# A change to a kernel

A Trainium2 kernel in Tile. Each change is traced through the code before it is run; then its result is given, and at the end why.

## The inputs

From the reference program:

~~~python
D_MODEL = 1024
BATCH = 1
SEQ = 1024
DEPTH = 1
GRID_W = 64
CTX_LEN = 256
ATT_HEADS = 16
ATT_KV_HEADS = 4
ATT_HEAD_DIM = 64
ATT_GROUP = ATT_HEADS // ATT_KV_HEADS
WINDOW = 128
ATT_BLOCK = 128
ROPE_BASE = 10000.0
ATT_SCALE = ATT_HEAD_DIM ** -0.5
ML_HEADS = 4
ML_QK_DIM = 128
ML_V_DIM = 256
ML_CHUNK = 128
D_FF = 2816
CONV_W = 3
EPS = 1e-6
NEG_INF = -1e30
ATT_Q_W = ATT_HEADS * ATT_HEAD_DIM
ATT_KV_W = ATT_KV_HEADS * ATT_HEAD_DIM
ML_QK_W = ML_HEADS * ML_QK_DIM
ML_V_W = ML_HEADS * ML_V_DIM
ML_GATE_W = 2 * 2 * ML_HEADS
IN_SPLITS = (ATT_Q_W, ATT_KV_W, ATT_KV_W, ML_QK_W, ML_QK_W, ML_V_W, ML_V_W, ML_GATE_W, D_MODEL, D_MODEL)
IN_W = ATT_Q_W + 2 * ATT_KV_W + 2 * ML_QK_W + 2 * ML_V_W + ML_GATE_W + 2 * D_MODEL
kernel_name = "hybrid_mlstm_swa_dit_layer"
_drawn_inputs = setup_inputs
def setup_inputs(seed: int = 0) -> dict:
    key = jax.random.key(seed)
    ks = jax.random.split(key, 24)
    f32 = jnp.float32
    def nrm(k, shape, scale):
        return jax.random.normal(k, shape, f32) * scale
    gate_offset = jnp.array([0.0, 3.0], f32).reshape(1, 1, 2, 1)
    return {
        "x": nrm(ks[0], (BATCH, SEQ, D_MODEL), 1.0),
        "c": nrm(ks[1], (BATCH, D_MODEL), 1.0),
        "ctx": nrm(ks[2], (BATCH, CTX_LEN, D_MODEL), 1.0),
        "c_ctx": nrm(ks[3], (D_MODEL,), 1.0),
        "w_mod": nrm(ks[4], (DEPTH, D_MODEL, 6 * D_MODEL), 0.5 * D_MODEL ** -0.5),
        "b_mod": nrm(ks[5], (DEPTH, 6 * D_MODEL), 0.02),
        "norm1_w": 1.0 + nrm(ks[6], (DEPTH, D_MODEL), 0.02),
        "w_in": nrm(ks[7], (DEPTH, D_MODEL, IN_W), D_MODEL ** -0.5),
        "q_norm_w": 1.0 + nrm(ks[8], (DEPTH, ATT_HEAD_DIM), 0.02),
        "k_norm_w": 1.0 + nrm(ks[9], (DEPTH, ATT_HEAD_DIM), 0.02),
        "attn_sink": nrm(ks[10], (DEPTH, ATT_HEADS), 0.5),
        "ml_gate_b": gate_offset + nrm(ks[11], (DEPTH, 2, 2, ML_HEADS), 0.3),
        "ml_norm_w": 1.0 + nrm(ks[12], (DEPTH, ML_V_W), 0.02),
        "w_branch_att": nrm(ks[13], (DEPTH, ATT_Q_W, D_MODEL), ATT_Q_W ** -0.5),
        "w_branch_ml": nrm(ks[14], (DEPTH, ML_V_W, D_MODEL), ML_V_W ** -0.5),
        "w_out": nrm(ks[15], (DEPTH, D_MODEL, D_MODEL), D_MODEL ** -0.5),
        "norm2_w": 1.0 + nrm(ks[16], (DEPTH, D_MODEL), 0.02),
        "w_up": nrm(ks[17], (DEPTH, D_MODEL, 2 * D_FF), D_MODEL ** -0.5),
        "conv_w": nrm(ks[18], (DEPTH, CONV_W, 2 * D_FF), CONV_W ** -0.5),
        "conv_b": nrm(ks[19], (DEPTH, 2 * D_FF), 0.02),
        "w_down": nrm(ks[20], (DEPTH, D_FF, D_MODEL), D_FF ** -0.5),
    }
def setup_inputs(seed=0):
    import zlib
    import numpy as np
    out = dict(_drawn_inputs(seed))
    spreads = {}
    factors = {'ctx': 4.151,
     'b_mod': 2.872,
     'norm1_w': 8.0,
     'q_norm_w': 8.0,
     'k_norm_w': 8.0,
     'attn_sink': 8.0,
     'ml_norm_w': 33.067,
     'norm2_w': 8.0,
     'conv_b': 8.0}
    for name, (base, spread) in spreads.items():
        noise = np.random.default_rng([zlib.crc32(name.encode()), seed]).standard_normal(out[name].shape)
        drawn = base * np.exp(spread * noise) if base else spread * noise
        out[name] = jnp.asarray(drawn.astype(out[name].dtype))
    for name, factor in factors.items():
        out[name] = (out[name] * factor).astype(out[name].dtype)
    return out
~~~

## The kernel

This version passes the check below. Parts that the changes do not touch are left out, as marked.

~~~python
import math
from contextlib import ExitStack
import concourse.bass as bass
import concourse.tile as tile
from concourse import mybir
from concourse._compat import with_exitstack
F32 = mybir.dt.float32
F32R = mybir.dt.float32r
AF = mybir.ActivationFunctionType
ALU = mybir.AluOpType
AX = mybir.AxisListType
PSUM = bass.MemoryType.PSUM
DRAM = bass.MemoryType.DRAM
P = 128
D = 1024
L = 1024
NCTX = 256
NT = NCTX + L
KT = D // P
NB = L // P
NCB = NCTX // P
NBLK = NT // P
HD = 64
NKV = 4
GRP = 4
MLH = 4
DQK = 128
DV = 256
DVA = 258
# ... lines 30 to 35 left out
def copy_act(nc, out, in_, scale=1.0):
    nc.scalar.activation(out, in_, AF.Copy, scale=scale)
def split_from(nc, hi, lo, src, eng="v"):
    copy_act(nc, hi, src)
    (nc.vector if eng == "v" else nc.gpsimd).tensor_tensor(lo, src, hi.bitcast(F32), op=ALU.subtract)
class Weights:
    def __init__(self, nc, tc, ctx, width, bufs, raw_bufs, name):
        self.nc = nc
        self.W = width
        self.name = name
        self.n = 0
        self.rp = ctx.enter_context(tc.tile_pool(name=f"{name}_raw", bufs=raw_bufs, reuse_waits="tile"))
        self.hp = ctx.enter_context(tc.tile_pool(name=f"{name}_h", bufs=bufs, reuse_waits="tile"))
        self.lp = ctx.enter_context(tc.tile_pool(name=f"{name}_l", bufs=bufs, reuse_waits="tile"))
    def pair(self, src, n, mul=None):
# ... lines 51 to 53 left out
        raw = self.rp.tile([P, 2, self.W], F32, tag="raw", name=f"{self.name}r{i}")[:, :, :n]
# ... lines 55 to 58 left out
        lo = self.lp.tile([P, 2, self.W], F32R, tag="l", name=f"{self.name}l{i}")[:, :, :n]
        split_from(nc, h, lo, raw)
        return h, lo
    def load(self, src, n):
        out = []
        for k2 in range(KT // 2):
            h, lo = self.pair(src[:, 2 * k2 : 2 * k2 + 2, :], n)
            for j in range(2):
                out.append((h[:, j], lo[:, j]))
        return out
def mm3(nc, ps, lhs, rhs, ls, rs, start=True, stop=True):
    n = len(lhs)
    for i in range(n):
        lh, ll = lhs[i]
        rh, rl = rhs[i]
        nc.tensor.matmul(ps, lh[:, ls], rh[:, rs], start=start and i == 0, stop=False)
        nc.tensor.matmul(ps, lh[:, ls], rl[:, rs], start=False, stop=False)
        nc.tensor.matmul(ps, ll[:, ls], rh[:, rs], start=False, stop=stop and i == n - 1)
def sl(a, n):
    return slice(a, a + n)
@with_exitstack
def layer_kernel(ctx: ExitStack, tc: tile.TileContext, A: dict, out: bass.AP, dbg=None):
    nc = tc.nc
    dbg = dbg or {}
    cp = ctx.enter_context(tc.tile_pool(name="cp", bufs=1, reuse_waits="tile"))
    dr = ctx.enter_context(tc.tile_pool(name="dr", bufs=1, space=DRAM, reuse_waits="tile"))
    ident = cp.tile([P, P], F32, name="ident")
# ... lines 86 to 88 left out
    attT_d = dr.tile([2, D, L], F32, name="attT_d")
    mlT_d = dr.tile([D, L], F32, name="mlT_d")
    sga_d = dr.tile([D, L], F32, name="sga_d")
    sgm_d = dr.tile([D, L], F32, name="sgm_d")
    vecT = cp.tile([P, 256], F32, name="vecT")
# ... lines 94 to 96 left out
    hp = ph1.enter_context(tc.tile_pool(name="hTp", bufs=1, reuse_waits="tile"))
    hH = [hp.tile([P, L], F32R, name=f"hH{k}") for k in range(KT)]
    hL = [hp.tile([P, L], F32R, name=f"hL{k}") for k in range(KT)]
    hT = list(zip(hH, hL))
    gtile = hp.tile([P, NBLK, 16], F32, name="gtile")
    gb = hp.tile([P, 16], F32, name="gb")
    rq = hp.tile([P, NB, 16], F32, name="rq")
# ... lines 104 to 123 stand in the diff
    mk_d = dr.tile([2, MLH * DQK, L], F32, name="mk_d")
    mkf_d = dr.tile([MLH * DQK, L], F32, name="mkf_d")
# ... lines 126 to 132 stand in the diff
        open_banks()
# ... lines 134 to 145 stand in the diff
        stage_tail(E, st)
    psx.close()
# ... lines 148 to 153 stand in the diff
        wp = st.enter_context(tc.tile_pool(name="stw", bufs=2, reuse_waits="tile"))
        xp = st.enter_context(tc.tile_pool(name="stx", bufs=5, reuse_waits="tile"))
        rows = sp.tile([P, 2, P], F32, name="vrows")
        nc.sync.dma_start(rows, A["vecs"].rearrange("(a p) c -> p a c", p=P))
        pv = tp_tile("pv")
# ... lines 159 to 161 left out
        sil = sp.tile([P, KT, 2], F32, name="sil")
# ... lines 163 to 177 left out
        pm0 = s_tile("pm0")
        pm = [pm0[:2, 0:512], pm0[:2, 512:1024], mm_tile("pm2")[:2], mm_tile("pm3")[:2]]
        xc = []
# ... lines 181 to 187 stand in the diff
                    sil[:, k],
                    w[:, (n % 2) * 512 : (n % 2 + 1) * 512],
                    start=k == 0,
# ... lines 191 to 198 left out
        for k2 in range(KT // 2):
            pt = tp_tile(f"xct{k2}")
            for j in range(2):
                for c in range(NCB):
                    k = 2 * k2 + j
                    nc.tensor.transpose(
# ... lines 205 to 211 stand in the diff
                copy_act(nc, dst, pm[n])
            else:
                nc.vector.tensor_copy(dst, pm[n])
# ... lines 215 to 266 left out
        for c in range(NCB):
# ... lines 268 to 281 left out
            for i, src in enumerate((kk, kl)):
                pt = tp_tile(f"kct{c}_{i}")
# ... lines 284 to 286 left out
                copy_act(nc, kct, pt)
                nc.sync.dma_start(E.kc_d[:, :, i, c * P : (c + 1) * P], kct.bitcast(F32).rearrange("p (h t) -> p h t", h=NKV))
        wvc = wts.load(A["w_vc"], 256)
# ... lines 290 to 299 stand in the diff
            if i % 2 == 0:
                latents(i // 2, xs if i == 0 else [load_norm(NCB + 4 + c) for c in range(4)])
            w = wts.load(A["w_cx"][i], 388)
# ... lines 303 to 325 stand in the diff
    with ExitStack() as st:
        tp = st.enter_context(tc.tile_pool(name="chT", bufs=1, reuse_waits="tile"))
        T = [[tp.tile([P, 1024], F32R, name=f"T{n}{x}{k}") for x in "hl"] for k in range(H) for n in ("13", "42")]
        T13, T42 = T[0::2], T[1::2]
        rawp = st.enter_context(tc.tile_pool(name="chr", bufs=2, reuse_waits="tile"))
        op4p = st.enter_context(tc.tile_pool(name="cho", bufs=8, reuse_waits="tile"))
        op2p = st.enter_context(tc.tile_pool(name="chq", bufs=3, reuse_waits="tile"))
# ... lines 333 to 339 stand in the diff
            return op2p.tile([P, 512], dt, tag="o2", name="c" + name)
        def bank(tag, n):
            return ps.tile([P, 512], F32, tag=tag, name="c" + n)
# ... lines 343 to 349 left out
        U = Units(
# ... lines 351 to 353 left out
        def sums(k):
            top, bot = op4(f"ft{k}", F32), op4(f"fb{k}", F32)
            nc.sync.dma_start(top, E.h_d[k * P : (k + 1) * P])
            nc.sync.dma_start(bot, E.h_d[(k + H) * P : (k + H + 1) * P])
            tt = nc.vector.tensor_tensor
            tt(top[:, t0], top[:, t1], top[:, t0], op=ALU.subtract)
            tt(top[:, t1], bot[:, t1], top[:, t1], op=ALU.subtract)
            tt(bot[:, t1], bot[:, t1], top[:, t0], op=ALU.subtract)
# ... lines 362 to 370 stand in the diff
            return rp.tile([P, 512], F32R, tag="pr", name=name, bufs=4)
        def store_split(src, dst, nm):
            hi, lo = pr(f"{nm}h"), pr(f"{nm}l")
# ... lines 374 to 411 left out
        def done(j, kind, i, us):
# ... lines 413 to 418 left out
            for c, u in enumerate(us):
                c += 2 * i
                r = sl(c * P, P)
                if kind in ("mk", "mq"):
# ... lines 423 to 425 left out
                    d = E.mk_d if kind == "mk" else E.mq_d
                    for t in range(2):
                        ts = sl(t * 512, 512)
# ... lines 429 to 490 stand in the diff
        for r in range(2):
            nc.sync.dma_start(K[r * HD : (r + 1) * HD, :, :L].bitcast(F32), E.k_d[g].rearrange("x i d t -> (i d) x t"))
        nc.sync.dma_start(K[:, :, L:].bitcast(F32), E.kc_d[:, g])
        V = kp.tile([P, NK, P], F32R, tag="V", name=f"V{g}")
# ... lines 495 to 498 left out
        nc.sync.dma_start(q.bitcast(F32), E.q_d[g].rearrange("h x i d t -> (x i d) h t")[:, :, t * 512 : (t + 1) * 512])
    def scores(g, b):
        n = f"{g}_{b}"
# ... lines 502 to 524 stand in the diff
            )
            Ps.append(pm)
        nc.gpsimd.tensor_tensor(st4[:, 8:12], st4[:, 0:4], sink[:, 4 * g : 4 * g + 4], op=ALU.add)
        nc.scalar.activation(st4[:, 8:12], st4[:, 8:12], AF.Exp)
        nc.gpsimd.tensor_tensor(st4[:, 8:12], st4[:, 8:12], st4[:, 4:8], op=ALU.add)
        nc.vector.reciprocal(st4[:, 12:16], st4[:, 8:12])
        for h in range(4):
            nc.gpsimd.tensor_scalar(Ps[h][:, :W], Ps[h][:, :W], st4[:, 12 + h : 13 + h], 1.0, op0=ALU.mult, op1=ALU.mult)
        S3[(g, b)] = (Ps, b0, b1)
# ... lines 534 to 546 stand in the diff
            v = G[g][1][:, vb]
            nc.tensor.matmul(po, v, ph, start=kb == 0, stop=False)
            nc.tensor.matmul(po, v, plo, start=False, stop=kb == nk - 1)
        o2 = wp.tile([P, 512], F32, tag="o2", name=f"o2{n}", bufs=2)
        copy_act(nc, o2, po)
        for i in range(2):
            nc.sync.dma_start(
# ... lines 554 to 584 stand in the diff
            if b == 0:
                load_q(g, 1)
# ... lines 587 to 599 stand in the diff
    mp = st.enter_context(tc.tile_pool(name="ml1", bufs=1, reuse_waits="tile"))
    ml = Ctx()
    zz = mp.tile([P, P], F32, name="zz")
# ... lines 603 to 606 left out
    def gate_math():
        with ExitStack() as sg:
            gp = sg.enter_context(tc.tile_pool(name="gt", bufs=1, reuse_waits="tile"))
# ... lines 610 to 706 left out
    ml.mp, ml.GC, ml.gate_math = mp, GC, gate_math
    return ml
def stage_mlstm(E, st, ml):
    nc, tc, A, ident, expo, hT, dr = E.nc, E.tc, E.A, E.ident, E.expo, E.hT, E.dr
    mm_tile, tp_tile, s_tile, mlT_d, gtile = E.mm_tile, E.tp_tile, E.s_tile, E.mlT_d, E.gtile
# ... lines 712 to 718 stand in the diff
    nc.sync.dma_start(mlmask, A["mlmask"])
    ones2 = mp.tile([P, 4], F32, name="ones2")
    nc.gpsimd.memset(ones2, 0.0)
    nc.gpsimd.memset(ones2[:, 0:1], 1.0)
    def b512(name):
        return wp.tile([P, 512], F32R, tag="b512", name=name, bufs=15)
    H = {}
    def orders(h):
# ... lines 727 to 739 stand in the diff
        nc.sync.dma_start(raw, E.mkf_d[rows])
        kc = kp.tile([P, NCB, DQK], F32, tag="kc", name=f"kc{h}")
        nc.sync.dma_start(kc, E.kx_d[:, :, rows].rearrange("c p d -> p c d"))
        ks, kT = [kc[:, c] for c in range(NCB)], []
        for t in range(2):
            hl = b512(f"kh{h}_{t}"), b512(f"kl{h}_{t}")
# ... lines 746 to 748 left out
            pt = E.tp_tile(f"kT{h}_{t}")
# ... lines 750 to 752 left out
            kb = kp.tile([P, 4, DQK], F32, tag="kb", name=f"kb{h}_{t}", bufs=4)
            copy_act(nc, kb.rearrange("p c d -> p (c d)"), pt)
            ks += [kb[:, c] for c in range(4)]
        H[h].update(k=ks, kT=kT)
    def load_q(h):
        qT = []
        for t in range(2):
            hl = b512(f"qh{h}_{t}"), b512(f"ql{h}_{t}")
            for x in range(2):
                nc.sync.dma_start(hl[x].bitcast(F32), E.mq_d[x, h * DQK : (h + 1) * DQK, t * 512 : (t + 1) * 512])
            qT.append(hl)
        H[h]["qT"] = qT
# ... lines 765 to 780 stand in the diff
        else:
            j = (NCB - 1 - c) if c < NCB else NCB + (NBLK - 1 - c)
        return d * 64 + h * NBLK + j
    def core(h):
# ... lines 785 to 815 left out
        def step(d, i, c, first):
# ... lines 817 to 838 left out
            if i < NBLK - 1:
# ... lines 840 to 853 left out
                if i >= NCB - 1:
                    ch = wp.tile([P, DVA], F32R, tag=f"CH{d}", name=f"CH{nm}", bufs=2)
                    cl = wp.tile([P, DVA], F32R, tag=f"CL{d}", name=f"CL{nm}", bufs=2)
                    split_from(nc, ch, cl, Cs[d])
# ... lines 858 to 863 stand in the diff
                seen.add(c)
        hd["hf"] = hf
    def readout(h):
        hf = H[h]["hf"]
        halves = (1, 0) if h % 2 == 0 else (0, 1)
        for t in halves:
            for c in range(4):
# ... lines 871 to 874 left out
                nc.scalar.activation(junk, x, AF.Square, accum_out=rr[:, 0:1])
                nc.gpsimd.tensor_scalar(rr[:, 0:1], rr[:, 0:1], 1.0 / DV, EPS, op0=ALU.mult, op1=ALU.add)
                nc.gpsimd.tensor_tensor(rr[:, 1:2], rr[:, 0:1], expo[:, 0:1], op=ALU.pow)
# ... lines 878 to 884 stand in the diff
                    nc.tensor.transpose(pt[:, c * P : (c + 1) * P], hf[:, 4 * t + c, v * P : (v + 1) * P], ident)
                nc.vector.scalar_tensor_tensor(
                    o, pt, mlw[:, 2 * h + v : 2 * h + v + 1], o, op0=ALU.mult, op1=ALU.mult
                )
                nc.sync.dma_start(mlT_d[r0 : r0 + P, t * 512 : (t + 1) * 512], o)
    wp = st.enter_context(tc.tile_pool(name="mlw", bufs=2, reuse_waits="tile"))
# ... lines 891 to 901 left out
def stage_tail(E, st):
    nc, tc, A, ident, expo, vecT, dr, out, dbg = E.nc, E.tc, E.A, E.ident, E.expo, E.vecT, E.dr, E.out, E.dbg
    attT_d, mlT_d, sga_d, sgm_d = E.attT_d, E.mlT_d, E.sga_d, E.sgm_d
    mm_tile, tp_tile, s_tile = E.mm_tile, E.tp_tile, E.s_tile
    V_N2, V_BM, V_CB, V_CW = 24, 32, 80, 124
    tp1 = st.enter_context(tc.tile_pool(name="tl1", bufs=1, reuse_waits="tile"))
    sX, sA = ExitStack(), ExitStack()
    rawp = st.enter_context(tc.tile_pool(name="ffr", bufs=2, reuse_waits="tile"))
    op4p = st.enter_context(tc.tile_pool(name="ffo", bufs=10, reuse_waits="tile"))
    op2p = st.enter_context(tc.tile_pool(name="ffq", bufs=4, reuse_waits="tile"))
    xts = [sX.enter_context(tc.tile_pool(name=f"xt{i}", bufs=8, reuse_waits="tile")) for i in range(7)]
# ... lines 913 to 917 left out
    def load_w(src, nm, gate=None):
        out = []
        for k4 in range(2):
            raw = rawp.tile([P, 4, 512], F32, tag="raw", name=f"{nm}r{k4}")
# ... lines 922 to 933 left out
    mp = sM.enter_context(tc.tile_pool(name="tlm", bufs=1, reuse_waits="tile"))
# ... lines 935 to 941 left out
    def load_T(src, nm, pools):
        r = [[], []]
        for t in range(2):
            for k in range(KT):
                raw = op2(f"{nm}r{k}_{t}", F32)
# ... lines 947 to 951 left out
                hl = [x512(f"{nm}{x}{k}_{t}", pool=pools[t][k // 4]) for x in "hl"]
                split_from(nc, hl[0], hl[1], raw)
                r[t].append(hl)
        return r
# ... lines 956 to 971 stand in the diff
                nc.tensor.matmul(ps, ones, rows[:, n * 512 : (n + 1) * 512], start=True, stop=True)
                nc.vector.tensor_tensor(dst[:, n * 512 : (n + 1) * 512], ps, bb[:, n * 512 : (n + 1) * 512], op=ALU.add)
        else:
            ps = mm_tile(f"ms{q}")
            for k in range(KT):
                nc.tensor.matmul(ps[:, k : k + 1], rows[:, k * P : (k + 1) * P], ones[:, 0:1], start=True, stop=True)
            b0 = V_BM + (2 + q) * KT
            nc.vector.tensor_tensor(m2[:, q - 1], ps[:, :KT], vecT[:, b0 : b0 + KT], op=ALU.add)
    aT = load_T([attT_d[0], attT_d[1]], "aT", ((0, 1), (2, 6)))
    for n in range(2):
# ... lines 982 to 988 stand in the diff
                sg = mp.tile([P, 512], F32, tag="sg", name=f"sga{n}_{c}_{t}", bufs=3)
                r0 = n * 512 + c * P
# ... lines 991 to 998 stand in the diff
    yT = [[None] * KT, [None] * KT]
    for n in range(2):
# ... lines 1001 to 1016 left out
    accp = sA.enter_context(tc.tile_pool(name="accp", bufs=8, side="right", reuse_waits="tile"))
    acc = [None] * NB
    for b in (4, 5, 6, 7, 0, 1, 2, 3):
        acc[b] = accp.tile([P, D], F32, tag="a", name=f"acc{b}")
# ... lines 1021 to 1023 left out
        ps = mm_tile(f"op{n}_{b}")
        mm3(nc, ps, yT[b // 4], w, sl((b % 4) * P, P), sl(0, 512))
        half = acc[b][:, n * 512 : (n + 1) * 512]
        nc.vector.tensor_tensor(half, ps, half, op=ALU.add)
# ... lines 1028 to 1036 left out
    def scale(b, dst=None):
        nc.vector.tensor_scalar(acc[b] if dst is None else dst, acc[b], RS[b][:, 3:4], None, op0=ALU.mult)
    H = KT // 2
    B = {}
    homes = dict(b11=5, b21=6, t2=4, t1=0, b22=1, t3=2, t4=3)
    def put(m, k, src, s=slice(0, 512)):
# ... lines 1043 to 1046 left out
        nc.scalar.activation(f, pt, AF.Identity, bias=m2[:, 0, k : k + 1], scale=m2[:, 1, k : k + 1])
# ... lines 1048 to 1060 left out
        pt = tp_tile(f"x2p{g}_{k}")
# ... lines 1062 to 1080 left out
    psc = E.psx_s
    U = Units(
# ... lines 1083 to 1085 left out
    )
    w = load_w(A["w_o"][0], "wo0", g1b[:, 0:512])
    for b in (4, 5, 6, 7, 0, 1, 2, 3):
# ... lines 1089 to 1095 stand in the diff
        square(b)
    xs = [(x512(f"xna{b}", F32, 4), x512(f"xnb{b}", F32, 4)) for b in range(4)]
    for b in range(4):
# ... lines 1099 to 1141 left out
    E.__dict__.update(xm_d=xm_d, g2b=g2b, sA=sA, sX=sX, x512=x512, rawp=rawp, op4=op4, op2=op2, accp=accp, U=U)
    stage_ffn(E, st)
def product(nc, ps, lhs, rhs, start, stop=True):
# ... lines 1145 to 1147 left out
        nc.tensor.matmul(ps, lh, rh, start=start and i == 0, stop=False, skip_group_check=True)
        nc.tensor.matmul(ps, lh, rl, start=False, stop=False, skip_group_check=True)
        nc.tensor.matmul(ps, ll, rh, start=False, stop=stop and i == n - 1, skip_group_check=True)
class Units:
    def __init__(self, nc, src, raw, op4, op2, bank, out, B):
        self.nc, self.src, self.raw, self.op4, self.op2, self.bank, self.out, self.B = nc, src, raw, op4, op2, bank, out, B
        self.raws, self.R1, self.mid, self.S, self.Q = {}, {}, {}, {}, {}
# ... lines 1155 to 1165 left out
        self.raws[j] = raw = self.raw(f"ur{j}")
# ... lines 1167 to 1181 left out
    def first(self, j):
        self.first_mm(j)
        self.first_ev(j)
    def prep(self, j):
        raw, t = self.raws[j], self.nc.vector.tensor_tensor
# ... lines 1187 to 1190 left out
        self.S[j] = s12
        self.Q[j] = [self.pair(j, "q1", self.op4, s12)]
    def prep2(self, j):
        raw, t = self.raws.pop(j), self.nc.vector.tensor_tensor
# ... lines 1195 to 1220 left out
def stage_ffn(E, st):
    nc, tc, A, vecT, dr, out = E.nc, E.tc, E.A, E.vecT, E.dr, E.out
    xm_d, g2b, U, ur = E.xm_d, E.g2b, E.U, E.accp
# ... lines 1224 to 1250 left out
        raw = rawp.tile([P, 2, D], F32, tag="raw", name=f"dr{t}_{i}")
# ... lines 1252 to 1272 left out
    sA.close()
    NI = NFC // 2
    dx = st.enter_context(tc.tile_pool(name="ffx", bufs=4, side="right", reuse_waits="tile"))
# ... lines 1276 to 1282 stand in the diff
            if t + i > 0:
                fr = dx.tile([P, 2, 512], F32, tag="fr", name=f"fr{t}_{i}", bufs=3)
                ready = operands(t, i, f_tile(fr, t, i), w_tile(t, i), E.x512)
# ... lines 1286 to 1305 left out
def host_arrays(inp):
# ... lines 1307 to 1309 left out
    def pk(w):
        return np.ascontiguousarray(w.reshape(-1, P, w.shape[1]).transpose(1, 0, 2))
# ... lines 1312 to 1320 left out
    wm = f["w_mod"][0]
# ... lines 1322 to 1326 left out
    aq, ak, av = wi[:, 0:1024], wi[:, 1024:1280], wi[:, 1280:1536]
    mq, mk, mv, mo = wi[:, 1536:2048], wi[:, 2048:2560], wi[:, 2560:3584], wi[:, 3584:4608]
    mg, ga, gm = wi[:, 4608:4624], wi[:, 4624:5648], wi[:, 5648:6672]
    a["w_kc"], a["w_vc"] = pk(ak), pk(av)
    cat = lambda *w: pk(np.concatenate(w, axis=1))
    a["w_v"] = cat(av, mg)
    cx = np.concatenate([mk, mv, mg], axis=1)
    a["w_cx"] = np.stack([pk(cx[:, i * 388 : (i + 1) * 388]) for i in range(4)])
# ... lines 1335 to 1341 stand in the diff
    a["w_ba"], a["w_bm"], a["w_o"] = halves(f["w_branch_att"][0]), halves(f["w_branch_ml"][0]), halves(f["w_out"][0])
    wu = f["w_up"][0]
    a["w_up"] = np.stack(
# ... lines 1345 to 1348 left out
    a["qkw"] = np.stack([np.tile(w[0].reshape(2, 32)[i], 4) for w in (f["q_norm_w"], f["k_norm_w"]) for i in range(2)], axis=1)
# ... lines 1350 to 1355 left out
    a["ropeT"] = np.stack([np.tile(r.T, (4, 1)) for r in (np.cos(ang), np.sin(ang))]).astype(np.float32)
    a["blk"] = np.kron(np.eye(4), np.ones((32, 32))).astype(np.float32)
    i = np.arange(P)
# ... lines 1359 to 1366 stand in the diff
    return {k: np.ascontiguousarray(v) for k, v in a.items()}
def kernel(**inputs):
    import numpy as np
# ... lines 1370 to 1373 left out
    A = {
# ... lines 1375 to 1382 left out
~~~

## The check

Each version is built for the chip and then run in the instruction-level simulator with its race detector on. The run must end, and the outputs must be finite and agree with the reference within bounds. A version can fail by a data race, a semaphore race, a deadlock, NaN or inf, wrong values, a read of memory that it has not written, or a refusal by the build. The simulator fills memory that was never written with NaN and refuses most reads of bytes that still belong to an earlier tile. Tile gives a tile its slot at its first write; tiles of one tag take their slots in the order in which the code first writes them, while other ready work may be reordered; a deadlock over slots is found when the kernel is built.

## Change 1, to the kernel above

~~~diff
--- before.py
+++ after.py
@@ -104,20 +104,18 @@
     psx = ExitStack()
     psx_s = ExitStack()
     def open_banks():
-        ps1 = psx.enter_context(tc.tile_pool(name="ps_mm", bufs=3, space=PSUM, reuse_waits="tile"))
+        ps1 = psx.enter_context(tc.tile_pool(name="ps_mm", bufs=2, space=PSUM, reuse_waits="tile"))
         pst = psx.enter_context(tc.tile_pool(name="ps_tp", bufs=3, space=PSUM, reuse_waits="tile"))
         pss = psx_s.enter_context(tc.tile_pool(name="ps_s", bufs=1, space=PSUM, reuse_waits="tile"))
         E.mm_tile = lambda name: ps1.tile([P, 512], F32, tag="mm", name=name)
         E.tp_tile = lambda name: pst.tile([P, 512], F32, tag="tp", name=name)
-        E.s_tile = lambda name: pss.tile([P, 1024], F32, tag="s", name=name)
+        E.s_tile = lambda name: pss.tile([P, 1536], F32, tag="s", name=name)
     kx_d = dr.tile([NCB, P, MLH * DQK], F32, name="kx_d")
-    vx_d = dr.tile([NCB, P, MLH * DV], F32, name="vx_d")
-    m2_d = dr.tile([4, P, D], F32, name="m2_d")
     q_d = dr.tile([NKV, GRP, 2, 2, 32, L], F32, name="q_d")
     k_d = dr.tile([NKV, 2, 2, 32, L], F32, name="k_d")
     kc_d = dr.tile([P, NKV, 2, NCTX], F32, name="kc_d")
     v_d = dr.tile([P, NKV, NCB + NB, P], F32, name="v_d")
-    mv_d = dr.tile([P, NB, MLH * DV], F32, name="mv_d")
+    mv_d = dr.tile([P, 2, NCB + NB, MLH * DV], F32, name="mv_d")
     h_d = dr.tile([D, L], F32, name="h_d")
     mo_d = dr.tile([D, L], F32, name="mo_d")
     mq_d = dr.tile([2, MLH * DQK, L], F32, name="mq_d")
@@ -126,7 +124,7 @@
     E = Ctx()
     E.__dict__.update(
         nc=nc, tc=tc, A=A, ident=ident, expo=expo, vecT=vecT, mods=mods, hT=hT, gtile=gtile, gb=gb, dr=dr, out=out,
-        attT_d=attT_d, psx_s=psx_s, mlT_d=mlT_d, sga_d=sga_d, sgm_d=sgm_d, kx_d=kx_d, vx_d=vx_d, m2_d=m2_d, dbg=dbg,
+        attT_d=attT_d, psx_s=psx_s, mlT_d=mlT_d, sga_d=sga_d, sgm_d=sgm_d, kx_d=kx_d, dbg=dbg,
         h_d=h_d, mo_d=mo_d, mq_d=mq_d, mk_d=mk_d, mkf_d=mkf_d, q_d=q_d, k_d=k_d, kc_d=kc_d, v_d=v_d, mv_d=mv_d, rq=rq,
     )
     with ExitStack() as st:
@@ -134,12 +132,13 @@
         stage_startup(E)
         psx_s.close()
         psx.close()
-    stage_channel(E)
+    sF = stage_channel(E)
     open_banks()
     with ExitStack() as st:
         ml = mlstm_setup(E, st)
         with ExitStack() as sa:
             stage_attention(E, sa, ml)
+        sF.close()
         stage_mlstm(E, st, ml)
     ph1.close()
     with ExitStack() as st:
@@ -148,6 +147,10 @@
 def stage_startup(E):
     nc, tc, A, ident, expo, vecT, mods = E.nc, E.tc, E.A, E.ident, E.expo, E.vecT, E.mods
     mm_tile, tp_tile, s_tile = E.mm_tile, E.tp_tile, E.s_tile
+    E.sVw = ExitStack()
+    vp = E.sVw.enter_context(tc.tile_pool(name="wvp", bufs=1, side="right", reuse_waits="tile"))
+    vw = [vp.tile([P, KT, 272], F32R, name=f"wv{x}") for x in "hl"]
+    E.w_v = [(vw[0][:, k], vw[1][:, k]) for k in range(KT)]
     with ExitStack() as st:
         wts = Weights(nc, tc, st, 400, 5, 2, "w1")
         sp = st.enter_context(tc.tile_pool(name="st1", bufs=1, reuse_waits="tile"))
@@ -181,7 +184,7 @@
         for k in range(KT):
             for n in range(4):
                 if n % 2 == 0:
-                    w = wp.tile([P, 1024], F32, tag="wm", name=f"wm{k}_{n}", bufs=6)
+                    w = wp.tile([P, 1024], F32, tag="wm", name=f"wm{k}_{n}", bufs=5)
                     nc.sync.dma_start(w, A["w_modA"][:, k, n * 512 : n * 512 + 1024])
                 nc.tensor.matmul(
                     pm[n],
@@ -205,7 +208,7 @@
                         pt[:, (2 * j + c) * P : (2 * j + c + 1) * P], xc[c][:, k * P : (k + 1) * P], ident
                     )
             nc.vector.tensor_copy(xcT[:, 2 * k2 : 2 * k2 + 2], pt.rearrange("p (k t) -> p k t", k=2))
-        mrow = [wp.tile([P, 1024], F32, tag="wm", name=f"mrow{i}", bufs=6)[:2] for i in range(2)]
+        mrow = [wp.tile([P, 1024], F32, tag="wm", name=f"mrow{i}", bufs=5)[:2] for i in range(2)]
         for n in range(4):
             dst = mrow[n // 2][:, (n % 2) * 512 : (n % 2 + 1) * 512]
             if n % 2:
@@ -290,10 +293,11 @@
         pvc = both("pvc", wvc, 256)
         def values(ps, b):
             v4 = ps[:, :256].rearrange("p (h d) -> p h d", d=HD)
-            vt = wp.tile([P, NKV, P], F32R, tag="vt", name=f"vt{b}", bufs=2)
+            vt = vp.tile([P, NKV, P], F32R, tag="vt", name=f"vt{b}", bufs=2)
             copy_act(nc, vt[:, :, 0:HD], v4)
             nc.vector.tensor_tensor(vt[:, :, HD:P], v4, vt[:, :, 0:HD].bitcast(F32), op=ALU.subtract)
             nc.sync.dma_start(E.v_d[:, :, b], vt.bitcast(F32))
+        E.values = values
         for c in range(NCB):
             values(pvc[c], c)
         for i in range(4):
@@ -303,23 +307,24 @@
             pcx = both(f"cx{i}_", w, 388)
             for c in range(NCB):
                 ps = pcx[c]
-                kvx = wp.tile([P, 388], F32, tag="kvx", name=f"kvx{i}_{c}", bufs=3)
+                kvx = wp.tile([P, 388], F32, tag="kvx", name=f"kvx{i}_{c}", bufs=2)
                 a, z = i * 388, (i + 1) * 388
                 mk, mv = min(max(512 - a, 0), 388), min(1536 - a, 388)
                 if mk > 0:
                     copy_act(nc, kvx[:, :mk], ps[:, :mk], scale=DQK ** -0.5)
                     nc.sync.dma_start(E.kx_d[c][:, a : a + mk], kvx[:, :mk])
                 if mk < mv:
-                    nc.vector.tensor_copy(kvx[:, mk:mv], ps[:, mk:mv])
-                    nc.sync.dma_start(E.vx_d[c][:, a + mk - 512 : a + mv - 512], kvx[:, mk:mv])
+                    n = mv - mk
+                    hl = [wp.tile([P, 388], F32R, tag=f"vx{x}", name=f"vx{x}{i}_{c}", bufs=1)[:, :n] for x in "hl"]
+                    split_from(nc, *hl, ps[:, mk:mv])
+                    for x in range(2):
+                        nc.sync.dma_start(E.mv_d[:, x, c, a + mk - 512 : a + mv - 512], hl[x].bitcast(F32))
                 if mv < 388:
                     nc.vector.tensor_tensor(E.gtile[:, c], ps[:, mv:388], E.gb, op=ALU.add)
-        w = wts.load(A["w_v"], 272)
-        for b in range(NB):
-            ps = mm_tile(f"pv{b}")
-            mm3(nc, ps[:, :272], E.hT, w, sl(b * P, P), sl(0, 272))
-            nc.vector.tensor_tensor(E.gtile[:, NCB + b], ps[:, 256:272], E.gb, op=ALU.add)
-            values(ps, NCB + b)
+        for k2 in range(KT // 2):
+            raw = wts.rp.tile([P, 2, 400], F32, tag="raw", name=f"wvr{k2}")[:, :, :272]
+            nc.sync.dma_start(raw, A["w_v"][:, 2 * k2 : 2 * k2 + 2])
+            split_from(nc, *[x[:, 2 * k2 : 2 * k2 + 2] for x in vw], raw)
 def stage_channel(E):
     nc, tc, A, hT, vecT, expo, ident = E.nc, E.tc, E.A, E.hT, E.vecT, E.expo, E.ident
     H = KT // 2
@@ -333,7 +338,6 @@
         up = st.enter_context(tc.tile_pool(name="chu", bufs=3, reuse_waits="tile"))
         ps = st.enter_context(tc.tile_pool(name="ps_c", bufs=2, space=PSUM, reuse_waits="tile"))
         s1 = ExitStack()
-        rp = s1.enter_context(tc.tile_pool(name="chp", bufs=1, reuse_waits="tile"))
         def op4(name, dt=F32R):
             return op4p.tile([P, 1024], dt, tag="o4", name="c" + name)
         def op2(name, dt=F32R):
@@ -362,9 +366,6 @@
             tt(bot[:, t0], bot[:, t0], bot[:, t1], op=ALU.subtract)
             split_from(nc, *T42[k], bot)
             split_from(nc, *T13[k], top)
-        cos, sin = rp.tile([P, L], F32, name="cosT"), rp.tile([P, L], F32, name="sinT")
-        blk = rp.tile([P, P], F32, name="blk")
-        qkw = rp.tile([P, 4], F32, name="qkw")
         def pf(name):
             return rp.tile([P, 512], F32, tag="pf", name=name, bufs=4)
         def pr(name):
@@ -429,62 +430,65 @@
                         store_split(u[:, ts], lambda x: d[x, r, ts], f"{kind}{c}{t}")
                 else:
                     nc.scalar.activation(u, u, AF.Sigmoid)
-                    nc.sync.dma_start(dict(mo=E.mo_d, ga=E.sga_d, gm=E.sgm_d)[kind][r], u)
-        M2 = {}
-        def mod2(n):
-            q, k = n // KT, n % KT
-            w = mp.tile([P, 512], F32, tag="wmb", name=f"wmb{n}", bufs=4)
-            nc.sync.dma_start(w, A["w_modB"][q][:, k])
-            if k == 0:
-                M2[q] = mp.tile([P, 512], F32, tag="macc", name=f"macc{q}", bufs=2)
-                nc.vector.tensor_scalar(M2[q], w, sil[:, 0:1], None, op0=ALU.mult)
-            else:
-                nc.vector.scalar_tensor_tensor(M2[q], w, sil[:, k : k + 1], M2[q], op0=ALU.mult, op1=ALU.add)
-            if k == KT - 1:
-                nc.sync.dma_start(E.m2_d[q // 2][:, (q % 2) * 512 : (q % 2 + 1) * 512], M2[q])
+                    nc.sync.dma_start(dict(mo=E.mo_d, ga=E.sga_d)[kind][r], u)
+        def values(b):
+            pv = bank("X", f"pv{b}")
+            mm3(nc, pv[:, :272], hT, E.w_v, sl(b * P, P), sl(0, 272))
+            nc.vector.tensor_tensor(E.gtile[:, NCB + b], pv[:, 256:272], E.gb, op=ALU.add)
+            E.values(pv, NCB + b)
         U.lead(0)
-        sums(0)
         U.lead(1)
-        sums(1)
-        U.first(0)
-        U.first(1)
-        sums(2)
-        sums(3)
+        for k in range(H):
+            sums(k)
+            values(2 * k)
+            values(2 * k + 1)
+        E.sVw.close()
+        rp = s1.enter_context(tc.tile_pool(name="chp", bufs=1, side="right", reuse_waits="tile"))
+        cos, sin = rp.tile([P, L], F32, name="cosT"), rp.tile([P, L], F32, name="sinT")
+        blk = rp.tile([P, P], F32, name="blk")
+        qkw = rp.tile([P, 4], F32, name="qkw")
         nc.sync.dma_start(cos, A["ropeT"][0])
         nc.sync.dma_start(sin, A["ropeT"][1])
         nc.sync.dma_start(blk, A["blk"])
         nc.sync.dma_start(qkw, A["qkw"])
-        NU, NS = len(CH_UNITS), 9
+        U.first(0)
+        U.first(1)
+        sF = ExitStack()
         for j, (kind, i) in enumerate(CH_UNITS):
             if j > 1:
                 U.lead(j)
                 U.first(j)
             done(j, kind, i, U.rest(j))
-            if j == NS - 1:
+            if j == 8:
                 s1.close()
-                mp = st.enter_context(tc.tile_pool(name="chm", bufs=1, reuse_waits="tile"))
-                sil = mp.tile([P, KT], F32, name="sil2")
-                nc.scalar.activation(sil, vecT[:, 0:8], AF.Silu)
-            if j >= NS:
-                for n in range(6 * (j - NS), min(6 * (j - NS + 1), 64)):
-                    mod2(n)
+                E.fw0 = sF.enter_context(tc.tile_pool(name="fw0", bufs=1, side="right", reuse_waits="tile"))
+            if j == len(CH_UNITS) - 3:
+                E.w_f0 = filler_weights(E, E.fw0, 0)
+        return sF
+def filler_weights(E, pool, h):
+    nc = E.nc
+    hi, lo = [pool.tile([P, KT, DV], F32R, tag=x, name=f"wv{x}{h}") for x in "hl"]
+    for k4 in range(2):
+        raw = pool.tile([P, 4, DV], F32, tag="r", name=f"wvr{h}_{k4}")
+        nc.sync.dma_start(raw, E.A["w_mv"][h][:, 4 * k4 : 4 * k4 + 4])
+        split_from(nc, hi[:, 4 * k4 : 4 * k4 + 4], lo[:, 4 * k4 : 4 * k4 + 4], raw)
+    return [(hi[:, k], lo[:, k]) for k in range(KT)]
 CH_UNITS = [
     ("k", 0), ("q", 0), ("mk", 0), ("q", 1), ("mk", 1), ("q", 2), ("mq", 0), ("q", 3), ("mq", 1),
-    *[(m, i) for m in ("mo", "ga", "gm") for i in range(4)],
+    *[(m, i) for m in ("mo", "ga") for i in range(4)],
 ]
 def stage_attention(E, st, ml):
     nc, tc, A, ident, hT = E.nc, E.tc, E.A, E.ident, E.hT
     mm_tile, tp_tile, s_tile, attT_d, rq = E.mm_tile, E.tp_tile, E.s_tile, E.attT_d, E.rq
     NK = NCB + NB
     mk = st.enter_context(tc.tile_pool(name="atm", bufs=1, reuse_waits="tile"))
-    maskA = mk.tile([P, 640], F32, name="maskA")
-    mask7 = mk.tile([P, 512], F32, name="mask7")
+    masks = mk.tile([P, 12 * P], F32, name="masks")
     nsink = mk.tile([P, 16], F32, name="nsink")
     sink = mk.tile([P, 16], F32, name="sink")
     kp = st.enter_context(tc.tile_pool(name="atk", bufs=2, reuse_waits="tile"))
     wp = st.enter_context(tc.tile_pool(name="atw", bufs=2, reuse_waits="tile"))
     pp = st.enter_context(tc.tile_pool(name="atp", bufs=4, reuse_waits="tile"))
-    fw = st.enter_context(tc.tile_pool(name="atf", bufs=2, reuse_waits="tile"))
+    fw = st.enter_context(tc.tile_pool(name="atf", bufs=1, reuse_waits="tile"))
     G, Q, S3, FW = {}, {}, {}, {}
     def load_kv(g):
         K = kp.tile([P, 2, L + NCTX], F32R, tag="K", name=f"K{g}")
@@ -502,23 +506,23 @@
         b0, b1 = max(b - 1, 0), min(b + 2, NB)
         nl = (b1 - b0) * P
         W = nl + NCTX
-        off = 512 - nl
-        mask = maskA[:, 128:640] if b == 0 else (mask7 if b == NB - 1 else maskA)
+        m0 = ((3, 1) if b == 0 else (0, 5) if b == NB - 1 else (7, 5))
         K = G[g][0]
         st4 = wp.tile([P, 16], F32, tag="st", name=f"st{n}", bufs=6)
         Ps = []
         for h in range(4):
-            ps = s_tile(f"s{n}_{h}")
             q = Q[(g, b // 4)][:, h, (b % 4) * P : (b % 4 + 1) * P]
+            lat, cx = (512 - nl, 512) if h % 2 == 0 else (1024, 768)
+            off = min(lat, cx)
             for r in range(2):
-                nc.tensor.matmul(ps[:, off:512], q, K[:, r, b0 * P : b1 * P], start=r == 0, stop=r == 1)
+                nc.tensor.matmul(S[:, lat : lat + nl], q, K[:, r, b0 * P : b1 * P], start=r == 0, stop=r == 1)
             for r in range(2):
-                nc.tensor.matmul(ps[:, 512 : 512 + NCTX], q, K[:, r, L:], start=r == 0, stop=r == 1)
-            pm = pp.tile([P, 640], F32, tag="P", name=f"P{n}_{h}", bufs=12)
+                nc.tensor.matmul(S[:, cx : cx + NCTX], q, K[:, r, L:], start=r == 0, stop=r == 1)
+            pm = pp.tile([P, 640], F32, tag="P", name=f"P{n}_{h}", bufs=10)
             hh = 4 * g + h
             nc.vector.tensor_tensor_reduce(
-                pm[:, :W], ps[:, off : off + W], mask[:, :W], scale=rq[:, b, hh : hh + 1], scalar=nsink[:, hh : hh + 1],
-                op0=ALU.add, op1=ALU.min, accum_out=st4[:, h : h + 1],
+                pm[:, :W], S[:, off : off + W], masks[:, m0[h % 2] * P : m0[h % 2] * P + W], scale=rq[:, b, hh : hh + 1],
+                scalar=nsink[:, hh : hh + 1], op0=ALU.add, op1=ALU.min, accum_out=st4[:, h : h + 1],
             )
             nc.scalar.activation(
                 pm[:, :W], pm[:, :W], AF.Exp, bias=st4[:, h : h + 1], scale=-1.0, accum_out=st4[:, 4 + h : 5 + h]
@@ -534,13 +538,15 @@
     def pv(g, b):
         n = f"{g}_{b}"
         Ps, b0, b1 = S3.pop((g, b))
+        nl = b1 - b0
         blocks = [NCB + i for i in range(b0, b1)] + list(range(NCB))
         nk = len(blocks)
         po = mm_tile(f"po{n}")
         for kb, vb in enumerate(blocks):
             pt = tp_tile(f"pt{n}_{kb}")
             for h in range(4):
-                nc.tensor.transpose(pt[:, h * P : (h + 1) * P], Ps[h][:, kb * P : (kb + 1) * P], ident)
+                o = (kb if h % 2 == 0 else (kb + NCB) % nk) * P
+                nc.tensor.transpose(pt[:, h * P : (h + 1) * P], Ps[h][:, o : o + P], ident)
             ph = pp.tile([P, 512], F32R, tag="ph", name=f"ph{n}_{kb}", bufs=3)
             plo = pp.tile([P, 512], F32R, tag="pl", name=f"pl{n}_{kb}", bufs=3)
             split_from(nc, ph, plo, pt)
@@ -554,31 +560,25 @@
                 attT_d[i, g * 256 : (g + 1) * 256, b * P : (b + 1) * P].rearrange("(h d) t -> d h t", d=HD),
                 o2[i * HD : (i + 1) * HD].rearrange("d (h t) -> d h t", h=4),
             )
-    def filler_w(h):
-        hi, lo = [fw.tile([P, KT, DV], F32R, tag=x, name=f"wv{x}{h}") for x in "hl"]
-        for k4 in range(2):
-            raw = fw.tile([P, 4, DV], F32, tag="r", name=f"wvr{h}_{k4}")
-            nc.sync.dma_start(raw, A["w_mv"][h][:, 4 * k4 : 4 * k4 + 4])
-            split_from(nc, hi[:, 4 * k4 : 4 * k4 + 4], lo[:, 4 * k4 : 4 * k4 + 4], raw)
-        FW[h] = [(hi[:, k], lo[:, k]) for k in range(KT)]
     def filler(n):
         h, b = n // NB, n % NB
         ps = mm_tile(f"kv{n}")
         mm3(nc, ps[:, :DV], hT, FW[h], sl(b * P, P), sl(0, DV))
-        o = fw.tile([P, DV], F32, tag="fo", name=f"fo{n}")
-        copy_act(nc, o, ps[:, :DV])
-        nc.sync.dma_start(E.mv_d[:, b, h * DV : (h + 1) * DV], o)
-        if b == 3 and h + 1 < MLH:
-            filler_w(h + 1)
-    filler_w(0)
+        hl = [fw.tile([P, DV], F32R, tag=f"fo{x}", name=f"fo{x}{n}", bufs=2) for x in "hl"]
+        split_from(nc, *hl, ps[:, :DV])
+        for x in range(2):
+            nc.sync.dma_start(E.mv_d[:, x, NCB + b, h * DV : (h + 1) * DV], hl[x].bitcast(F32))
+        if b == 1 and h + 1 < MLH:
+            FW[h + 1] = filler_weights(E, E.fw0 if h % 2 else fw, h + 1)
+    S = s_tile("S")
+    FW[0] = E.w_f0
     load_kv(0)
     load_q(0, 0)
     nc.sync.dma_start(sink, A["sink"].to_broadcast([P, 16]))
-    nc.sync.dma_start(maskA, A["maskA"])
-    nc.sync.dma_start(mask7, A["mask7"])
+    nc.sync.dma_start(masks, A["masks"])
     nc.gpsimd.tensor_scalar(nsink, sink, -1.0, 1.0, op0=ALU.mult, op1=ALU.mult)
     seq = [(g, b) for g in range(NKV) for b in range(NB)]
-    N = len(seq)
+    N, done = len(seq), 0
     for n in range(N + 2):
         if n < N:
             g, b = seq[n]
@@ -587,13 +587,19 @@
             if b == 4 and g + 1 < NKV:
                 load_kv(g + 1)
                 load_q(g + 1, 0)
-            scores(g, b)
         if 0 <= n - 2 < N:
             pv(*seq[n - 2])
         if n < N:
-            filler(n)
+            scores(*seq[n])
+        todo = min(2 * n + 2, 8 + max(n - 3, 0) * 20 // 28)
+        while done < todo:
+            filler(done)
+            done += 1
         if n == 2:
             ml.gate_math()
+    while done < 32:
+        filler(done)
+        done += 1
 def mlstm_setup(E, st):
     nc, tc, A, ident, dr, gtile = E.nc, E.tc, E.A, E.ident, E.dr, E.gtile
     tp_tile = E.tp_tile
@@ -712,7 +718,7 @@
     GC = ml.GC
     mp = st.enter_context(tc.tile_pool(name="ml2", bufs=1, reuse_waits="tile"))
     kp = st.enter_context(tc.tile_pool(name="mlk", bufs=2, reuse_waits="tile"))
-    vp = st.enter_context(tc.tile_pool(name="mlv", bufs=14, reuse_waits="tile"))
+    vp = st.enter_context(tc.tile_pool(name="mlv", bufs=5, reuse_waits="tile"))
     mlw = mp.tile([P, 2 * MLH], F32, name="mlw")
     nc.sync.dma_start(mlw, A["ml_norm_w"])
     mlmask = mp.tile([P, 2, P], F32, name="mlmask")
@@ -727,13 +733,6 @@
         f = list(range(NBLK))
         bk = [1, 0] + list(range(NBLK - 1, NCB - 1, -1))
         return [(0, f), (1, bk)] if h % 2 == 0 else [(1, bk), (0, f)]
-    def v_tiles(h, j, src):
-        vh = vp.tile([P, DVA], F32R, tag="VH", name=f"VH{h}_{j}")
-        vl = vp.tile([P, DVA], F32R, tag="VL", name=f"VL{h}_{j}")
-        nc.gpsimd.tensor_copy(vh[:, DV:DVA], ones2[:, 0:2])
-        nc.gpsimd.tensor_copy(vl[:, DV:DVA], ones2[:, 2:4])
-        split_from(nc, vh[:, 0:DV], vl[:, 0:DV], src)
-        return vh, vl
     def load_k(h):
         rows = sl(h * DQK, DQK)
         raw = wp.tile([P, L], F32, tag="qk", name=f"kr{h}", bufs=2)
@@ -765,16 +764,31 @@
     def load_v(h):
         vs = [None] * NBLK
         hs = sl(h * DV, DV)
-        raws = {}
-        for j in orders(h)[0][1]:
-            t = (j - NCB) // 4 if j >= NCB else -1
-            if t not in raws:
-                n = NCB if t < 0 else 4
-                raws[t] = kp.tile([P, 4, DV], F32, tag="vr", name=f"vr{h}_{t}", bufs=3)
-                src = E.vx_d[:, :, hs].rearrange("c p d -> p c d") if t < 0 else E.mv_d[:, 4 * t : 4 * t + 4, hs]
-                nc.sync.dma_start(raws[t][:, :n], src)
-            vs[j] = v_tiles(h, j, raws[t][:, j if t < 0 else (j - NCB) % 4])
+        groups = ((0, NCB), (NCB, NCB + 4), (NCB + 4, NBLK))
+        for a, z in groups if h % 2 == 0 else (groups[0], groups[2], groups[1]):
+            hl = [vp.tile([P, 4, DVA], F32R, tag=f"V{x}", name=f"V{x}{h}_{a}") for x in "HL"]
+            for x in range(2):
+                o = ones2[:, None, 2 * x : 2 * x + 2].to_broadcast([P, z - a, 2])
+                nc.gpsimd.tensor_copy(hl[x][:, : z - a, DV:DVA], o)
+                nc.sync.dma_start(hl[x][:, : z - a, 0:DV].bitcast(F32), E.mv_d[:, x, a:z, hs])
+            for j in range(a, z):
+                vs[j] = hl[0][:, j - a], hl[1][:, j - a]
         H[h] = dict(V=vs)
+    fp = st.enter_context(tc.tile_pool(name="mlf", bufs=2, reuse_waits="tile"))
+    FW = {}
+    def filler(n):
+        c, t = n // 2, n % 2
+        if t == 0:
+            raw = fp.tile([P, KT, P], F32, tag="fr", name=f"fr{c}", bufs=1)
+            nc.sync.dma_start(raw, A["w_gm"][c])
+            hl = [fp.tile([P, KT, P], F32R, tag=f"f{x}", name=f"f{x}{c}") for x in "hl"]
+            split_from(nc, *hl, raw)
+            FW[c] = [(hl[0][:, k], hl[1][:, k]) for k in range(KT)]
+        ps = mm_tile(f"g{n}")
+        mm3(nc, ps, FW[c], hT, sl(0, P), sl(t * 512, 512))
+        o = fp.tile([P, 512], F32, tag="fo", name=f"fo{n}")
+        nc.scalar.activation(o, ps, AF.Sigmoid)
+        nc.sync.dma_start(E.sgm_d[c * P : (c + 1) * P, t * 512 : (t + 1) * 512], o)
     def rowidx(d, h, c):
         if d == 0:
             j = c
@@ -858,6 +872,8 @@
                     CHL[d] = (ch, cl)
         seen = set()
         for i in range(NBLK):
+            if i % 3 == 1 or i == 9:
+                filler(4 * h + (i // 3))
             for d, order in orders(h):
                 c = order[i]
                 step(d, i, c, c not in seen)
@@ -878,7 +894,7 @@
                 nc.gpsimd.tensor_scalar(x, x, rr[:, 1:2], 1.0, op0=ALU.mult, op1=ALU.mult)
             for v in range(2):
                 r0 = h * DV + v * P
-                o = wp.tile([P, 512], F32, tag="mo", name=f"mo{h}_{t}_{v}", bufs=3)
+                o = wp.tile([P, 512], F32, tag="mo", name=f"mo{h}_{t}_{v}", bufs=2)
                 nc.sync.dma_start(o, E.mo_d[r0 : r0 + P, t * 512 : (t + 1) * 512])
                 pt = tp_tile(f"mt{h}_{t}_{v}")
                 for c in range(4):
@@ -956,16 +972,25 @@
     g1b = tp1.tile([P, D], F32, name="g1b")
     g2b = tp1.tile([P, D], F32, name="g2b")
     m2 = tp1.tile([P, 2, KT], F32, name="m2")
-    def mod_load(q):
-        rows = mp.tile([P, D], F32, tag="macc", name=f"macc{q}", bufs=2)
-        nc.sync.dma_start(rows, E.m2_d[q])
-        bb = None
+    sil = tp1.tile([P, KT], F32, name="sil2")
+    nc.scalar.activation(sil, vecT[:, 0:8], AF.Silu)
+    M2 = [None] * 4
+    def mod2(n):
+        q, k = n // (2 * KT), n % (2 * KT) // 2
+        if n % (2 * KT) == 0:
+            M2[q] = mp.tile([P, D], F32, tag="macc", name=f"macc{q}", bufs=2)
+        w = mp.tile([P, 512], F32, tag="wmod", name=f"wmb{n}", bufs=4)
+        nc.sync.dma_start(w, A["w_modB"][2 * q + n % 2][:, k])
+        acc = M2[q][:, (n % 2) * 512 : (n % 2 + 1) * 512]
+        if k == 0:
+            nc.vector.tensor_scalar(acc, w, sil[:, 0:1], None, op0=ALU.mult)
+        else:
+            nc.vector.scalar_tensor_tensor(acc, w, sil[:, k : k + 1], acc, op0=ALU.mult, op1=ALU.add)
+    def mod_row(q):
+        rows = M2[q]
         if q in (0, 3):
             bb = mp.tile([P, D], F32, tag="wmb", name=f"bb{q}", bufs=1)
             nc.sync.dma_start(bb, A["b_modG"][q // 3 : q // 3 + 1].to_broadcast([P, D]))
-        return rows, bb
-    def mod_row(q, rows, bb):
-        if q in (0, 3):
             dst = g1b if q == 0 else g2b
             for n in range(2):
                 ps = mm_tile(f"mg{q}_{n}")
@@ -982,7 +1007,6 @@
         w = load_w(A["w_ba"][n], f"wba{n}")
         for t in range(2):
             q = 2 * n + t
-            mr = mod_load(q)
             for c in range(4):
                 ps = mm_tile(f"ya{n}_{c}_{t}")
                 mm3(nc, ps, w, aT[t], sl(c * P, P), sl(0, 512))
@@ -991,8 +1015,11 @@
                 nc.sync.dma_start(sg, sga_d[r0 : r0 + P, t * 512 : (t + 1) * 512])
                 nc.vector.tensor_tensor(sg, ps, sg, op=ALU.mult)
                 nc.sync.dma_start(y1_d[r0 : r0 + P, t * 512 : (t + 1) * 512], sg)
-                if c == 2:
-                    mod_row(q, *mr)
+                for i in range(4):
+                    mod2(16 * q + 4 * c + i)
+                if c == 0 and q > 0:
+                    mod_row(q - 1)
+    mod_row(3)
     nc.vector.scalar_tensor_tensor(m2[:, 1], m2[:, 1], 1.0, vecT[:, V_N2 : V_N2 + KT], op0=ALU.add, op1=ALU.mult)
     nc.vector.tensor_scalar(m2[:, 1], m2[:, 1], float(D) ** 0.5, None, op0=ALU.mult)
     mT = load_T([mlT_d], "mT", ((3, 4), (5, 6)))
@@ -1089,7 +1116,7 @@
         project(0, b, w)
     w = load_w(A["w_o"][1], "wo1", g1b[:, 512:1024])
     E.psx_s.close()
-    psc = st.enter_context(tc.tile_pool(name="ps_c", bufs=2, space=PSUM, reuse_waits="tile"))
+    psc = st.enter_context(tc.tile_pool(name="ps_c", bufs=3, space=PSUM, reuse_waits="tile"))
     E.c_tile = lambda n: psc.tile([P, 512], F32, tag="C", name=n)
     for b in range(4):
         project(1, b, w)
@@ -1276,7 +1303,7 @@
     TAIL = 3
     for t in range(2):
         xm = [dx.tile([P, D], F32, tag="xm", name=f"xm{t}_{c}") for c in range(4)]
-        banks = [E.c_tile, E.c_tile, E.tp_tile, E.tp_tile, E.tp_tile, E.mm_tile, E.mm_tile, E.mm_tile]
+        banks = [E.c_tile, E.c_tile, E.c_tile, E.tp_tile, E.tp_tile, E.tp_tile, E.mm_tile, E.mm_tile]
         ps = [[banks[2 * c + n](f"dn{t}_{c}_{n}") for n in range(2)] for c in range(4)]
         ops = []
         for i in range(NI):
@@ -1335,7 +1362,8 @@
     a["w_mv"] = np.stack([pk(mv[:, h * 256 : (h + 1) * 256]) for h in range(4)])
     rot = lambda w: w.reshape(-1, 4, 2, 32).transpose(0, 2, 1, 3).reshape(-1, 256)
     unit = lambda w, i: w[:, i * 256 : (i + 1) * 256]
-    src = dict(q=aq, k=ak, mk=mk, mq=mq, mo=mo, ga=ga, gm=gm)
+    src = dict(q=aq, k=ak, mk=mk, mq=mq, mo=mo, ga=ga)
+    a["w_gm"] = np.stack([pk(gm[:, c * P : (c + 1) * P]) for c in range(8)])
     a["w_ch"] = np.stack([pk(rot(unit(src[m], i)) if m in "qk" else unit(src[m], i)) for m, i in CH_UNITS])
     def halves(w):
         return np.stack([pk(w[:, :512]), pk(w[:, 512:])])
@@ -1359,8 +1387,7 @@
     prev = np.where(i[None, :] >= i[:, None], 0.0, NEG)
     nxt = np.where(i[None, :] <= i[:, None], 0.0, NEG)
     z = np.zeros((P, P))
-    a["maskA"] = np.concatenate([prev, z, nxt, z, z], axis=1).astype(np.float32)
-    a["mask7"] = np.concatenate([prev, z, z, z], axis=1).astype(np.float32)
+    a["masks"] = np.concatenate([prev, z, z, z, nxt, z, z, prev, z, nxt, z, z], axis=1).astype(np.float32)
     fw = np.where(i[:, None] <= i[None, :], 0.0, NEG)
     bw = np.where(i[:, None] >= i[None, :], 0.0, NEG)
     a["mlmask"] = np.stack([fw, bw], axis=1).astype(np.float32)
~~~

### Trace

1. Hunks in order.
- `open_banks`: `ps_mm` 3→2 bufs, tag `s` grows to [P,1536]; `vx_d`, `m2_d` go; `mv_d` becomes [P,2,10,1024].
- `stage_channel` returns `sF`, closed after attention.
- Startup: right-side pool `wvp` holds `vw` and tag `vt`; `wm` 5 bufs, `kvx` 2; context values split into `mv_d`; `w_v` split into `vw`.
- Channel: `values(b)` on tag `X`; `chp` opened later on the right; `fw0`; `gm` units and `mod2` removed.
- Attention: one tile `S`, one `masks`, odd-head layout, `P` 10 bufs, new filler schedule.
- mLSTM: tags `VH`/`VL` by group, 5 bufs; pool `mlf`, gate filler; `mo` 2 bufs.
- Tail: `mod2`, `mod_row`, `ps_c` 3 bufs, `banks`. Host: `w_gm`, `masks`.

2. PSUM count. Attention and mLSTM: 2 + 3 + 3 = 8 banks. Tail after `psx_s.close()`: 2 + 3 + 3 = 8, and `banks` asks for 3 C, 3 tp, 2 mm. In startup `pm2`, `pm3` fill both `mm` slots and are freed by the `mrow` copies. `both` makes NCB = 2 results; its body is left out.

3. Startup. With `wm` at 5, `mrow0` and `mrow1` are tiles 17 and 18 and take the slots of tiles 12 and 13, freed by the k=5 and k=6 matmuls. Each `vx` tile (1 buf) is stored straight after its split. Columns of `mv_d[:, x, c]`: i=1 gives mk=124, 0:264; i=2 264:652; i=3 mv=372, 652:1024. Full cover. `vw` k-slices 0:2 … 6:8 are all written.

4. Right-side pools open and close as wvp, chp, fw0, each closed before the next opens. `pf` and `pr` bind `rp` late; `sums` and `values` do not call them before `rp` is assigned. `CH_UNITS` has 17 entries: `fw0` opens at j=8, `w_f0` loads at j=14. `values(0..7)` writes `gtile[:, 2:10]` and `v_d` blocks 2..9 before attention.

5. Layout of `S`. Even heads: local at 512−nl:512 (bank 0), context 512:768 (bank 1). Odd heads: context 768:1024 (bank 1), local 1024:1024+nl (bank 2). Both contexts share bank 1. Does the odd `start=True` spoil the even group? The Trainium skill, "PSUM — Partial Sum Buffer", states that a first matmul clears the written-bits of its bank, not the data. Each group is two consecutive matmuls ending in `stop=r == 1`, so no group is open when the next starts, and the even scores stay readable. Engine accesses to one bank of one tile are ordered by Tile.

6. Masks, blocks [prev,z,z,z,nxt,z,z,prev,z,nxt,z,z] numbered 0..11.
- b=0, W=512: even from 3: z,nxt,z,z. Odd from 1: z,z | z,nxt. Right.
- b=7: even from 0: prev,z,z,z. Odd from 5: z,z | prev,z. Right.
- middle, W=640: even from 7: prev,z,nxt,z,z, ending at column 1536. Odd from 5: z,z | prev,z,nxt. Right.
In `pv`, nk=5, odd head: kb=0→2, 2→4, 3→0, 4→1; nk=4: 0→2, 1→3, 2→0, 3→1. Local blocks map behind the two context blocks, as stored.

7. Tag `P`, 10 bufs. At step n, `pv(n-2)` is now written before `scores(n)`. It frees four tiles, leaving four live plus four new: 8 ≤ 10.

8. Filler schedule. `todo`: n=0..3 gives 2,4,6,8; n=31 gives 8+560//28 = 28; n=32 28; n=33 29; the final loop finishes 29..31. Weights: filler 1 loads FW[1] into `fw`; filler 9 (h=1) loads FW[2] into `fw0`, whose FW[0] readers are fillers 0..7; filler 17 loads FW[3] into `fw`, after fillers 8..15. Each slot's readers are written earlier. All of `mv_d` blocks 2..9 are stored.

9. `load_v`: three tiles per tag per head, 5 bufs. Is a cycle possible? Before, 14 bufs held 10 tiles plus 4 of the next head; now 3 plus 2. The third tile of head h+1 waits for the context group of head h, used at i=0,1 in both orders. The calling lines 891–901 are left out.

10. Who writes `hl[x][:, :, 0:DV]`? `nc.sync.dma_start(hl[x][:, : z - a, 0:DV].bitcast(F32), E.mv_d[...])`: F32 to F32, no cast, the same form as the `K` load. The Trainium skill, "DMA: Bandwidth & Descriptors", says a float32r destination always casts; the bitcast removes that. Runs are 1024 bytes at element-aligned offsets (row step 1032 bytes). The ones columns come from GpSimd, SBUF to SBUF, with a zero step on a later dim of the source. Only rows :z−a are written and only those enter `vs`.

11. mLSTM filler: i=1,4,7,9 give 4h+0..3, so n=0..15, c=0..7, t=0,1: all of `sgm_d`. `FW[c]` is made at t=0 before t=1. `hT` lives until `ph1.close()`. The filler tile `g{n}` is read at once by the sigmoid. Does `step` hold more than two `mm` tiles, or one across i? Lines 817–853 are left out.

12. SBUF in the mLSTM stage. V tiles: before 2×14×1032 = 28,896 plus `vr` 12,288 = 41,184; now 2×5×4128 = 41,280. `mlf` adds 4096 + 16,384 + 4096 = 24,576; `mo` saves 2048. Growth is about 22 KiB. In attention: `masks` +1,536, `P` −5,120, `atf` plus `fw0` 20,480×2 + 4,096 against 40,960 + 2,048: a slight net fall. Totals cannot be formed from the printed lines; the trimmed bufs are the visible counterweight.

13. Tail. `mod2(16q+4c+i)` covers n=0..63; `w_modB[2q + n%2][:, k]` into half n%2 equals the old `m2_d[q//2]` half q%2. Each half starts at k=0 with an overwrite. `macc` 2 bufs: `mod_row(q-1)` follows the first four `mod2` of q, so M2[q] and M2[q−1] are live; M2[q+1] is written after `mod_row(q-1)`. `mod_row(1)`, `mod_row(2)` write `m2` before the `m2[:, 1]` scaling. Tag `wmod` adds 8 KiB to `tlm`, plus 32 bytes for `sil2`. `mm` tiles `ya`, `mg`, `ms` are each consumed before two more are written, so two slots suffice.

14. Weighing. No printed line gives a certain fault: masks, probability offsets, filler counts and DRAM coverage all close. Open risks rest on unprinted lines: SBUF space in the mLSTM and tail stages, and slot pressure from two `mm` banks. The riskiest new access is the pair of context groups sharing bank 1 of `S`, closed by `start=r == 0, stop=r == 1` on consecutive matmuls. The version is expected to pass.

Verdict before the run: it passes the check (chance of passing: 66 in 100).

### Result

The version passed the check.

## Why change 1 passed

A near version deadlocked:

~~~text
DeadlockException: Deadlock detected!
Tile dn0_3_1_16887 (needed by I-16909, InstMatmult from kernel.py::1174) is waiting for a slot of tag 'mm' of pool 'ps_mm' (bufs=2); all of that tag's slots are held by dn0_2_1_16885, dn0_3_0_16886.
Tile dwh00_6_1_17334 (needed by I-17340, InstActivation from kernel.py::37) is waiting for a slot of tag 'x' of pool 'xt1' (bufs=8); all of that tag's slots are held by dfh0_2_0_17016, dfh0_6_1_17332, dfl0_2_0_17017, dfl0_6_1_17333, dwh10_1_1_16956, dwh10_6_0_17324, dwl10_1_1_16957, dwl10_6_0_17325.
[cut]
~~~

From that version to this one:

~~~diff
--- before.py
+++ after.py
@@ -588,7 +588,8 @@
                 load_kv(g + 1)
                 load_q(g + 1, 0)
-            scores(g, b)
         if 0 <= n - 2 < N:
             pv(*seq[n - 2])
+        if n < N:
+            scores(*seq[n])
         todo = min(2 * n + 2, 8 + max(n - 3, 0) * 20 // 28)
         while done < todo:
@@ -1116,5 +1117,5 @@
     w = load_w(A["w_o"][1], "wo1", g1b[:, 512:1024])
     E.psx_s.close()
-    psc = st.enter_context(tc.tile_pool(name="ps_c", bufs=2, space=PSUM, reuse_waits="tile"))
+    psc = st.enter_context(tc.tile_pool(name="ps_c", bufs=3, space=PSUM, reuse_waits="tile"))
     E.c_tile = lambda n: psc.tile([P, 512], F32, tag="C", name=n)
     for b in range(4):
@@ -1303,5 +1304,5 @@
     for t in range(2):
         xm = [dx.tile([P, D], F32, tag="xm", name=f"xm{t}_{c}") for c in range(4)]
-        banks = [E.c_tile, E.c_tile, E.tp_tile, E.tp_tile, E.tp_tile, E.mm_tile, E.mm_tile, E.mm_tile]
+        banks = [E.c_tile, E.c_tile, E.c_tile, E.tp_tile, E.tp_tile, E.tp_tile, E.mm_tile, E.mm_tile]
         ps = [[banks[2 * c + n](f"dn{t}_{c}_{n}") for n in range(2)] for c in range(4)]
         ops = []
~~~

The weakest place is the down projection in `stage_ffn`. It builds eight PSUM tiles `dn{t}_{c}_{n}` ahead of `for i in range(NI)`, and the change cuts `ps_mm` to `bufs=2`.

The rule comes from the message: a tile waits while all slots of its tag are held. So `banks` may not ask a tag for more tiles at once than its `bufs`.

The near version kept three `E.mm_tile` entries, at indices 5, 6 and 7: `dn0_2_1`, `dn0_3_0`, `dn0_3_1`. The message shows the first two holding both `mm` slots and `dn0_3_1_16887` waiting. The holders likely accumulate over every `i`; those matmul lines are left out. The wait on pool `xt1` is likely a consequence, as operands pile up behind the stalled matmul. A deadlock found at build gives no program.

The starting kernel had the same list, protected by `ps_mm` at `bufs=3`.

This version lists 3 C, 3 tp and 2 mm, and opens `ps_c` with `bufs=3`. `E.psx_s.close()` first frees the three banks of the [P, 1536] tile, so the total is 2 + 3 + 3 = 8, the bank count in the Trainium skill, "PSUM — Partial Sum Buffer". Behaviour on a chip: not run.

The trace in hindsight. The forecast was right. Step 2 decided it: "`banks` asks for 3 C, 3 tp, 2 mm", which matches pools of 3, 3 and 2 bufs. Step 14 named bank 1 of `S` as the riskiest access, whereas the near run failed at `banks`.

Steps 2 (`both`), 9 (calling order of `load_v`), 11 (`mm` tiles in `step`) and 12 (SBUF totals) rested on left-out lines. The pass settles those doubts for the build and simulator: the space fits, and two `mm` slots and five V slots give no cycle. It settles nothing about the chip.

To carry over. When a change lowers a PSUM pool's `bufs`, find every later place that holds several tiles of that tag open together. Count them per tag against the new `bufs`, and recount the pools against eight banks.
